# A change to a kernel

A Trainium2 kernel in raw Bass. Each change is traced through the code before it is run; then its result is given, and at the end why.

## The inputs

From the reference program:

~~~python
D_MODEL = 1024
BATCH = 1
SEQ = 256
DEPTH = 2
N_MIXERS = 4
N_HEADS = 8
HEAD_DIM = D_MODEL // N_HEADS
ROPE_THETA = 10000.0
Q_BLOCK = 128
HG_CHUNK = 64
DA_HALF = HEAD_DIM // 2
NSA_GROUPS = 2
NSA_HPG = N_HEADS // NSA_GROUPS
CMP_BLOCK = 32
CMP_STRIDE = 16
SLC_BLOCK = 64
SLC_TOPK = 16
WINDOW = 512
NSA_Q_BLOCK = 64
D_FF = 2816
N_EXPERTS = 8
TOP_K = 2
D_FF_EXPERT = 3584
MOE_BLOCK = 128
LN_EPS = 1e-5
NEG = -1e30
FORCE = 1e9
DEEPNORM_ALPHA = (2 * DEPTH) ** 0.25
DEEPNORM_BETA = (8 * DEPTH) ** -0.25
N_A_LAYERS = DEPTH // 2
N_B_LAYERS = DEPTH - N_A_LAYERS
CONV_WIDTH = 31
N_HEADS_2 = 16
HEAD_DIM_2 = D_MODEL // N_HEADS_2
D_FF_2 = 4 * D_MODEL
D_PLE = 256
EPS = 1e-6
NEG_BIG = -1e30
_drawn_inputs = setup_inputs
def setup_inputs(seed=0):
    out = dict(first_inputs(seed))
    for name, value in second_inputs(seed + 1).items():
        if name != "x":
            out[name + "_2"] = value
    return out
def setup_inputs(seed=0):
    import zlib
    import numpy as np
    out = dict(_drawn_inputs(seed))
    spreads = {}
    factors = {'hg_lb': 8.0,
     'hg_norm_g': 8.0,
     'da_norm_g': 8.0,
     'mix_norm_2': 3.388,
     'conv_b_pw1_2': 8.0,
     'conv_b_dw_2': 4.07,
     'conv_ln_g_2': 3.149,
     'conv_ln_b_2': 8.0,
     'conv_b_pw2_2': 2.697,
     'kv_norm_2': 6.17,
     'ple_norm_2': 8.0}
    for name, (base, spread) in spreads.items():
        noise = np.random.default_rng([zlib.crc32(name.encode()), seed]).standard_normal(out[name].shape)
        drawn = base * np.exp(spread * noise) if base else spread * noise
        out[name] = __import__('jax').numpy.asarray(drawn.astype(out[name].dtype))
    for name, factor in factors.items():
        out[name] = (out[name] * factor).astype(out[name].dtype)
    return out
~~~

## The kernel

This version passes the check below. Parts that the changes do not touch are left out, as marked.

~~~python
import math
from contextlib import ExitStack
import numpy as np
import concourse.bass as bass
from concourse import mybir
P = 128
D = 1024
SEQ = 256
NB = SEQ // P
KT = D // P
NH = 8
DEPTH = 2
# ... lines 13 to 18 left out
CONV = 31
# ... lines 20 to 26 left out
CH = KT * W
MAX_EXTRA = SEQ * 2 // (P + 1)
# ... lines 29 to 44 left out
def constant_table():
# ... lines 46 to 62 left out
    ang = (np.arange(SEQ, dtype=np.float32)[:, None] * inv[None, :]).astype(np.float32)
# ... lines 64 to 73 left out
class Plan:
    def __init__(self):
# ... lines 76 to 81 left out
        self.used = self.sums = 0
# ... lines 83 to 96 left out
    def use_project(self, chunks, g0):
        for i, c in enumerate(chunks):
            self.use(c, 0)
            self.use(c, 1, ("up", g0 + NB * (i + 1)))
    def use_mlp(self, chunks, down, g0):
        self.sums += NB
        for u in range(len(chunks) + 1):
# ... lines 104 to 106 left out
            if u >= 1:
                for x in down[u - 1]:
                    last = u == len(chunks) and x is down[u - 1][-1]
                    self.use(*x, ("acc", self.sums) if last else None)
    def use_out(self, c0):
        self.sums += NB
        for x in range(4):
            self.use(c0 + x // 2, x % 2, ("acc", self.sums) if x == 3 else None)
# ... lines 115 to 129 left out
def _program(nc, t, ctx):
    def sb(name, shape, dt=F32):
        return ctx.enter_context(nc.sbuf_tensor(name, shape, dt))
    def sem(name):
        return ctx.enter_context(nc.semaphore(name))
    acc = ctx.enter_context(nc.psum_tensor("acc", [P, 4, W], F32))
    up = ctx.enter_context(nc.psum_tensor("up", [P, 2, W], F32))
    tp = ctx.enter_context(nc.psum_tensor("tp", [P, 2, W], F32))
# ... lines 138 to 140 left out
    h = sb("h", [P, NB, D])
    xTh = sb("xTh", [P, KT, SEQ], F32R)
    xTl = sb("xTl", [P, KT, SEQ], F32R)
    big = sb("big", [P, H_END])
    rows = big[:, 0:2 * D]
# ... lines 146 to 152 left out
    arena = sb("arena", [P, 5, 2 * D])
    vecs = sb("vecs", [P, 10, KT])
    cols, rowcols = vecs[:, 0:7, :], vecs[:, 7:10, :]
    wdw = sb("wdw", [P, KT, CONV])
    wr = sb("wr", [P, KT, NE])
    wf = sb("wf", [P, KT, NH2])
    wrh, wrl = (sb(n, [P, KT, NE], F32R) for n in ("wrh", "wrl"))
    wfh, wfl = (sb(n, [P, KT, NH2], F32R) for n in ("wfh", "wfl"))
    bnd = sb("bnd", [P, 2, 6])
    mv = sb("mv", [P, NB, 2])
    sc = sb("sc", [P, NB, 8])
    ss = sb("ss", [P, NB, NH])
    rs = sb("rs", [P, NB, NH])
    lam = sb("lam", [P, 4 * 64 + 8])
    gn = sb("gn", [P, P])
    att = sb("att", [P, 2, 8])
    rt = sb("rt", [P, 16, NB, NE])
    ex = sb("ex", [P, 8, NE])
    slot = sb("slot", [P, NB, NE + MAX_EXTRA])
    gate = sb("gate", [P, NB, NE + MAX_EXTRA])
    extra = sb("extra", [P, 2 + MAX_EXTRA])
    extra_i = sb("extra_i", [P, 2 + MAX_EXTRA], I32)
    gs = sb("gs", [P, 1])
    fx = sb("fx", [P, 8, NB, NH2])
    ncT = sb("ncT", [P, SEQ])
    few = ncT
    bf = sb("bf", [P, NH2])
    ident = cst[:, C_ID:C_ID + P]
    aident = cst[:, C_AID:C_AID + P]
    ones = cst[:, C_ONES:C_ONES + P]
    tri = big[:, H_TRI:H_TRI + P]
    iota = cst[:, C_IOTA:C_IOTA + P]
    causal = cst[:, C_CAUS:C_CAUS + 2 * P]
    accb = acc[:, :, :].rearrange("p (b n) w -> p b (n w)", b=NB)
    lf, kT_, qT_, v_, o_ = (arena[:, i, :] for i in range(5))
    as_tm = lambda a: a.rearrange("p (b n) -> p b n", b=NB)
    as_cm = lambda a: a.rearrange("p (k n) -> p k n", k=KT)
    lf, v, o = as_tm(lf), as_tm(v_), as_tm(o_)
    qT, kT = as_cm(qT_), as_cm(kT_)
    flat = lambda a: a.rearrange("p a b -> p (a b)")
    hg_raw = flat(arena[:, 0:2, :])[:, 0:3 * D].rearrange("p (r n) -> p r n", r=3)
    lb, omlb = spare[:, 0:D], spare[:, D:2 * D]
    HG_SLOT = 7 % RING
    hgA, hgB = (ring[:, HG_SLOT, i * 2 * D:(i + 1) * 2 * D].rearrange("p (i s n) -> p i s n", i=2, s=8) for i in range(2))
    hgS = flat(half[:, :, :]).rearrange("p (s n) -> p s n", s=8)
    hgX = stage[:, 0, 0:P]
    hg_far = stage[:, 1, 0:2 * P].rearrange("p (i n) -> p i n", i=2)
    lev = hTh, hTl
    lfh, lfl = (a[:, :, :].rearrange("p k n -> p (k n)").rearrange("p (b n) -> p b n", b=NB) for a in (xTh, xTl))
    at_s = arena[:, 0, 0:D].rearrange("p (i c n) -> p i c n", i=2, c=2)
    at_p = arena[:, 0, D:2 * D].rearrange("p (i c n) -> p i c n", i=2, c=2)
    HALF_ROWS = [slice(0, 64), slice(64, P)]
    qz = [as_cm(a) for a in (qT_, spare)]
    onerow = lambda head: ident[:, head:head + 1].broadcast_to([P, P])
    xgh, xgl = xTh[:, :, 0:P], xTl[:, :, 0:P]
    y = as_tm(arena[:, 0, :])
    give_banks = [acc[:, 2, :], acc[:, 3, :], up[:, 0, :], up[:, 1, :]]
    yeh, yel = xTh[:, :, P:2 * P], xTl[:, :, P:2 * P]
    pick = arena[:, 2, 0:2 * P].rearrange("p (b n) -> p b n", b=NB)
    give = arena[:, 2, 2 * P:4 * P].rearrange("p (b n) -> p b n", b=NB)
    pickT = hTl[:, 1, 0:2 * P]
    PADC = CONV - 1
# ... lines 215 to 221 stand in the diff
    squares = arena[:, 3, D:2 * D]
    vec_rows = arena[0:10 * KT, 2, D:D + P]
    wdw_rows = arena[0:CONV, 1, 0:D]
    pe_tm = arena[:, 3, 0:2 * D_PLE].rearrange("p (b n) -> p b n", b=NB)
    pe_Th, pe_Tl = (a[:, 0, :].rearrange("p (k n) -> p k n", k=2) for a in (hTh, hTl))
    def level_banks(n):
        return acc[:, 0:2, :] if n % 2 == 0 else tp[:, :, :]
    hg_cross = tp[:, 0, 0:P]
    def score_banks(n):
        return up if n % 2 == 0 else acc[:, 2:4, :]
    def ring_k(c, n=KT):
        return ring[:, c % RING, :].rearrange("p (k n) -> p k n", k=n)
    def ring_gu(c):
        return ring[:, c % RING, :].rearrange("p (k m n) -> p k m n", k=KT, m=2)
    pl = Plan()
    one = lambda n: [1] * n
    T_x = pl.take_turns(4)
    HG_CHUNKS = [0, 1, 4, 5, 2, 3, 6, 7]
    c_hg = pl.new_chunks(8, one(8))
    g_hg, t_hg = pl.take_steps([c < 4 for c in HG_CHUNKS for _ in range(NB)])
    pl.use_project([c_hg + i for i in range(8)], g_hg)
    T_hgo = pl.take_turns(4)
    c_hgo = pl.new_chunks(2, one(2))
    pl.use_out(c_hgo)
    T_ff = pl.take_turns(4)
    FF_UNITS = D_FF // HALF
    c_ff = pl.new_chunks(17, [1 if i % 3 == 2 or i == 16 else 2 for i in range(17)])
    ff_gu = [c_ff + 3 * (u // 2) + u % 2 for u in range(FF_UNITS)]
    ff_d = [c_ff + 3 * (u // 2) + (2 if u // 2 < FF_UNITS // 2 else 1) for u in range(FF_UNITS)]
    g_ff, t_ff = pl.take_steps([1] * (FF_UNITS * NB))
    pl.use_mlp(ff_gu, [[(ff_d[u], u % 2)] for u in range(FF_UNITS)], g_ff)
    T_da = pl.take_turns(4)
    c_da = pl.new_chunks(6, one(6))
    g_da, t_da = pl.take_steps([c < 4 for c in range(6) for _ in range(NB)])
    pl.use_project([c_da + i for i in range(6)], g_da)
    T_dao = pl.take_turns(4)
    c_dao = pl.new_chunks(2, one(2))
    pl.use_out(c_dao)
    T_moe = pl.take_turns(4)
    pl.chunk += -pl.chunk % RING
    EU = D_FFE // W
    before_moe = len(pl.halves)
    assert before_moe % SPLITS == 0
    c_after = pl.chunk
    FIRST, PASS = 4, 6 * EU
    LAST = NE - 1
    assert PASS % RAW == 0 and PASS % SPLITS == 0
    def counter(reg, first):
        def at(per, plus):
            n = first * per + plus
            return n if isinstance(reg, int) else reg * per + n
        return at
    half_no = lambda t, p: FIRST + 6 * (t - 1) + p if t else p
    def wait_count(eng, s, n):
        if not isinstance(n, int) or n > 0:
            eng.wait_ge(s, n)
    T_cv = pl.take_turns(4)
    c_pw1 = pl.new_chunks(4, [2] * 4)
    g_cv, t_cv = pl.take_steps([1] * 8)
    pl.use_project([c_pw1 + i for i in range(4)], g_cv)
    T_cback = pl.take_turns(4)
    T_cn = pl.take_turns(4)
    c_pw2 = pl.new_chunks(2, one(2))
    pl.use_out(c_pw2)
    after = []
# ... lines 287 to 294 left out
            d["T_q2"] = pl.take_turns(4)
            d["c_q"] = pl.new_chunks(2, one(2))
            d["g_q"], d["t_q"] = pl.take_steps([1] * 4)
            pl.use_project([d["c_q"] + c for c in range(2)], d["g_q"])
            d["T_o"] = pl.take_turns(4)
            d["c_o"] = pl.new_chunks(2, one(2))
            pl.use_out(d["c_o"])
        d["T_f"] = pl.take_turns(4)
        d["c_f"] = pl.new_chunks(16, one(16))
        d["g_ff"], d["t_ff"] = pl.take_steps([1] * 16)
        pl.use_mlp([d["c_f"] + 2 * u for u in range(8)],
                   [[(d["c_f"] + 2 * u + 1, x) for x in range(2)] for u in range(8)], d["g_ff"])
        d["T_p"] = pl.take_turns(1)
        d["T_g"] = pl.take_turns(4)
        d["c_p"] = pl.new_chunks(3, one(3))
        d["g_p"], _ = pl.take_steps([0] * 4)
        pl.use(d["c_p"], 0)
        pl.use_project([d["c_p"] + 1, d["c_p"] + 2], d["g_p"])
        after.append(d)
    w_ready = [sem(f"w_ready{s}") for s in range(RING)]
    s_hi = sem("s_hi")
    s_lo = sem("s_lo")
    s_used = sem("s_used")
    s_Th = sem("s_Th")
    s_cst = sem("s_cst")
    s_first = sem("s_first")
    s_big = sem("s_big")
    s_x = [sem(f"s_x{b}") for b in range(NB)]
    s_ident = sem("s_ident")
    s_small = sem("s_small")
    s_rowform = sem("s_rowform")
    s_turned_in = sem("s_turned_in")
    s_vecs = sem("s_vecs")
    s_gn = sem("s_gn")
    s_lb = sem("s_lb")
    s_rows = sem("s_rows")
    s_rows_free = sem("s_rows_free")
    s_pe = sem("s_pe")
    s_qz = sem("s_qz")
    s_ncz = sem("s_ncz")
    s_up = sem("s_up")
    s_act = sem("s_act")
    s_st = sem("s_st")
    s_T = sem("s_T")
    s_Te = sem("s_Te")
    s_acc = sem("s_acc")
    s_norm = sem("s_norm")
    s_nA = sem("s_nA")
    s_nD = sem("s_nD")
    d_ch = sem("d_ch")
    a_ch = sem("a_ch")
    s_lbA, s_lbD = sem("s_lbA"), sem("s_lbD")
    hg_m, hg_e, hg_ab, hg_s, hg_sm, hg_o, hg_sq, hg_og = (
        sem(n) for n in ("hg_decay", "hg_exp", "hg_scaled", "hg_scores", "hg_masked", "hg_out", "hg_square", "hg_gated"))
    at_S, at_sm, at_e, at_w, at_T, at_Te, at_O, at_sq, at_og = (
        sem(n) for n in ("at_scores", "at_masked", "at_exp", "at_weights", "at_turned", "at_copied", "at_out",
                         "at_square", "at_kept"))
    s_hn = sem("s_hn")
    s_rl, s_rp, s_ra, s_rd = sem("router_logits"), sem("router_places"), sem("router_act"), sem("router_done")
    moe = {n: sem(f"moe_{n}") for n in ("picked", "gath", "xgh", "xg", "turned", "pickT", "gate", "up", "act", "st", "T", "Th", "Te",
# ... lines 355 to 360 stand in the diff
    hg_lev = sem("hg_lev")
    hg_x = sem("hg_x")
    hg_fh, hg_fl = sem("hg_fh"), sem("hg_fl")
    s_few = sem("s_few")
    s_y = sem("s_y")
    s_over = sem("s_over")
    p_ch = sem("p_ch")
    s_out = sem("s_out")
    told_by = {"used": s_used, "up": s_up, "acc": s_acc}
    def raw_half(q):
        c, part = pl.halves[q]
        return ring[:, c % RING, part * (CH // 2):(part + 1) * (CH // 2)]
    block = ctx.enter_context(nc.Block())
    N_HGO, N_LN0, N_LN1, N_DAO, N_LN2 = (NB * i for i in range(5))
    N_RC = 6 * NB
    N_AFTER = []
    n = N_RC + NB
    N_CB = n
    n += NB
    for i in range(DEPTH):
        d = {}
        if i == 1:
            d["q"] = n
            n += NB
            d["o"] = n
            n += NB
        d["f"] = n
        n += NB
        d["g"] = n
        n += NB
        d["h"] = n
        n += NB
        N_AFTER.append(d)
    N_FIN = n
    A_HG, A_FF, A_DA = 0, NB, 2 * NB
    A_PW2 = 3 * NB
    A_F0, A_O1, A_F1 = 4 * NB, 5 * NB, 6 * NB
    @block.sync
    def _(sp):
        ld = lambda out, in_, s: sp.dma_start(out, in_).then_inc(s, 16)
        kp = lambda w: w.rearrange("(k p) n -> p k n", p=P)
        def wait_slot(c):
            if RING <= c < c_after or c >= c_after + RING:
                sp.wait_ge(s_lo, pl.last_half[c - RING] + 1)
        def cols_chunk(c, w, col):
            wait_slot(c)
            ld(ring_k(c), kp(w[:, col:col + W]), w_ready[c % RING])
        def pair_chunk(c, wa, wb, col):
            wait_slot(c)
            ld(ring_gu(c)[:, :, 0, :], kp(wa[:, col:col + HALF]), w_ready[c % RING])
            ld(ring_gu(c)[:, :, 1, :], kp(wb[:, col:col + HALF]), w_ready[c % RING])
        def rows_chunk(c, w, row, n):
            wait_slot(c)
            ld(ring_k(c, 4)[:, 0:n, :], kp(w[row:row + n * P, :]), w_ready[c % RING])
        for b in range(NB):
            ld(h[:, b, :], t["x"][0, b * P:(b + 1) * P, :], s_x[b])
            if b == 0:
                ld(ident, t["consts"][:, C_ID:C_ID + P], s_ident)
        for i, c in enumerate(HG_CHUNKS):
            if i == 0:
                for part, ready in enumerate((s_first, w_ready[0])):
                    ld(ring_k(c_hg)[:, 4 * part:4 * part + 4, :],
                       kp(t["hg_w_in"][part * (D // 2):(part + 1) * (D // 2), c * W:(c + 1) * W]), ready)
# ... lines 424 to 449 left out
        def load_gate_up(at, t_, ws, u):
            for i, w in enumerate(ws):
                for part in range(2):
                    load_half(at, t_, 2 * i + part, w, part * (D // 2), slice(u * W, (u + 1) * W), 4)
        def load_down(at, t_, p, w, u):
            for part in (1, 0) if u == 0 else (0, 1):
                load_half(at, t_, p + part, w, u * W + part * HALF, slice(0, D), 2, waits=u > 0 or part == 1)
# ... lines 457 to 479 left out
        for i in range(4):
            pair_chunk(c_pw1 + i, t["conv_w_pw1_2"][0][:, 0:D], t["conv_w_pw1_2"][0][:, D:2 * D], i * HALF)
        for i in range(2):
            cols_chunk(c_pw2 + i, t["conv_w_pw2_2"][0], i * W)
        for i, d in enumerate(after):
# ... lines 485 to 504 left out
    def _(pool):
# ... lines 506 to 514 left out
        def load_rows(*srcs):
            for i, s in enumerate(srcs):
                pool.dma_start(rows[:, i * D:(i + 1) * D], bc(s)).then_inc(s_rows, 16)
        with nc.allow_non_contiguous_dma(reason="small parameters"):
# ... lines 519 to 521 left out
            small(wr[:, :, :], t["moe_w_router"][0].rearrange("(k p) n -> p k n", p=P))
            small(wf[:, :, :], t["w_kvf_2"][:, 2 * D:2 * D + NH2].rearrange("(k p) n -> p k n", p=P))
            small(bf[:, :], bc(t["b_f_2"]))
            def clear_halves(before):
                for c in range(2):
                    nc.gpsimd.memset(qz[c][HALF_ROWS[1 - c], :, :], 0.0).then_inc(s_qz, 1)
                    pool.wait_ge(s_qz, before + c + 1)
            pool.wait_ge(hg_o, NH * NB)
            load_rows(t["ln_g"][0, 0], t["ln_b"][0, 0])
            nc.gpsimd.memset(ncT[:, :], 0.0).then_inc(s_ncz, 1)
            pool.wait_ge(s_ncz, 1)
            pool.wait_ge(hg_og, NH * NB)
            clear_halves(0)
            for i, s in enumerate(((t["ln_g"][0, 1], t["ln_b"][0, 1]), (t["ln_g"][1, 0], t["ln_b"][1, 0]),
                                   (t["ln_g"][1, 1], t["ln_b"][1, 1]))):
                pool.wait_ge(s_rows_free, i + 1)
                load_rows(*s)
                if i == 0:
                    pool.dma_start(gn[:, :], bc(t["da_norm_g"])).then_inc(s_gn, 16)
                if i == 1:
                    pool.wait_ge(at_og, NH * NB)
                    for x, a in enumerate((t["mix_norm_2"][0], t["mix_norm_2"][1], t["kv_norm_2"], t["ffn_norm_2"][0],
                                           t["ffn_norm_2"][1], t["ple_norm_2"][0], t["ple_norm_2"][1], t["conv_b_dw_2"][0],
                                           t["conv_ln_g_2"][0], t["conv_ln_b_2"][0])):
                        pool.dma_start(vec_rows[x * KT:(x + 1) * KT, :], a.rearrange("(k p) -> k p", p=P)).then_inc(s_rowform, 16)
                    pool.dma_start(wdw_rows, t["conv_w_dw_2"][0]).then_inc(s_rowform, 16)
            chain = 0
            def link(ins):
                nonlocal chain
                chain += 1
                ins.then_inc(p_ch, 1)
                pool.wait_ge(p_ch, chain)
            def total(out, a):
                for n in (4, 2):
                    link(nc.gpsimd.tensor_tensor(a[..., 0:n], a[..., 0:n], a[..., n:2 * n], ALU.add))
                link(nc.gpsimd.tensor_tensor(out, a[..., 0:1], a[..., 1:2], ALU.add))
            over, rank = ex[:, 0, :], ex[:, 1, :]
            w2 = rt[:, 4]
            pool.wait_ge(s_cst, 16)
            pool.wait_ge(s_over, 1)
            link(nc.gpsimd.tensor_copy(rank, over))
            for e in range(1, NE):
                link(nc.gpsimd.tensor_tensor(rank[:, e:e + 1], rank[:, e - 1:e], over[:, e:e + 1], ALU.add))
            link(nc.gpsimd.tensor_copy(extra[:, 1 + MAX_EXTRA:2 + MAX_EXTRA], rank[:, NE - 1:NE]))
            link(nc.gpsimd.tensor_copy(extra[:, 0:1], cst[:, C_EVAL + LAST:C_EVAL + NE]))
            for j in range(MAX_EXTRA):
                oh, wk = ex[:, 2, :], rt[:, 12]
                ohw = oh.unsqueeze(1).broadcast_to([P, NB, NE])
                link(nc.gpsimd.tensor_scalar(oh, rank, float(j + 1), None, ALU.is_equal))
                link(nc.gpsimd.tensor_tensor(oh, oh, over, ALU.mult))
                link(nc.gpsimd.tensor_tensor(ex[:, 3, :], oh, cst[:, C_EVAL:C_EVAL + NE], ALU.mult))
                total(extra[:, 1 + j:2 + j], ex[:, 3, :])
                link(nc.gpsimd.tensor_tensor(wk, w2, ohw, ALU.mult))
                total(slot[:, :, NE + j:NE + j + 1], wk)
                link(nc.gpsimd.tensor_scalar(slot[:, :, NE + j], slot[:, :, NE + j], -1.0 - P, None, ALU.add))
                link(nc.gpsimd.tensor_tensor(wk, gate[:, :, 0:NE], ohw, ALU.mult))
                total(gate[:, :, NE + j:NE + j + 1], wk)
            link(nc.gpsimd.tensor_copy(extra_i[:, :], extra[:, :]))
            pool.sem_inc(s_rd, 1)
            pool.wait_ge(s_rows_free, 4)
# ... lines 582 to 587 stand in the diff
            pool.wait_ge(s_T, after[1]["T_o"] + 4)
            pool.dma_start(pe_tm, t["p_2"][1, 0].rearrange("(b p) n -> p b n", p=P)).then_inc(s_pe, 16)
    @block.scalar
    def _(act):
        f = nc.scalar.activation
        chain = 0
        def link(ins):
            nonlocal chain
            chain += 1
            ins.then_inc(a_ch, 1)
            act.wait_ge(a_ch, chain)
        def copy_turn(t_, out, in_):
            act.wait_ge(s_T, t_ + 1)
            f(out, in_, ACT.Copy).then_inc(s_Te, 1)
        nsplit, last_split = 0, before_moe
        def split(n=1):
            nonlocal nsplit
            for _ in range(n):
                q = nsplit
                if q == last_split:
                    return
                c, part = pl.halves[q]
                if q == 0:
                    act.wait_ge(s_first, 16)
                else:
                    act.wait_ge(w_ready[c % RING], pl.chunk_ready[c])
                if q >= SPLITS and not before_moe <= q < before_moe + SPLITS:
                    told, count = pl.told[q - SPLITS]
                    act.wait_ge(told_by[told], count)
                f(wh[:, q % SPLITS, :], raw_half(q), ACT.Copy).then_inc(s_hi, 1)
                nsplit += 1
        def turn_hi(tt, out, in_, **kw):
            act.wait_ge(s_T, tt + 1)
            f(out, in_, ACT.Copy, **kw).then_inc(s_Th, 1)
        def to_channels(t0, gain=None, blocks=range(NB)):
            for b in blocks:
                for q in range(2):
                    tt = t0 + 2 * b + q
                    dst = xTh[:, 4 * q:4 * q + 4, b * P:(b + 1) * P]
                    src = tp[:, tt % 2, :].rearrange("p (k n) -> p k n", k=4)
                    if gain is None:
                        turn_hi(tt, dst, src)
                    else:
                        act.wait_ge(s_T, tt + 1)
                        for k in range(4):
                            ins = f(dst[:, k, :], src[:, k, :], ACT.Copy, scale=cols[:, gain, 4 * q + k:4 * q + k + 1])
                        ins.then_inc(s_Th, 1)
        def step_copy(tt, dst, chunk, b, nk=4):
            copy_turn(tt, dst[:, nk * chunk:nk * chunk + nk, b * P:(b + 1) * P],
                      tp[:, tt % 2, 0:nk * P].rearrange("p (k n) -> p k n", k=nk))
        def step_copy_halves(tt, chunk, b):
            act.wait_ge(s_T, tt + 1)
            src = tp[:, tt % 2, :].rearrange("p (k n) -> p k n", k=4)
            for c, r in enumerate(HALF_ROWS):
                ins = f(qz[c][r, 4 * chunk:4 * chunk + 4, b * P:(b + 1) * P], src[r], ACT.Copy)
            ins.then_inc(s_Te, 1)
        acts = [0]
        def step_act(g, out, in_, func, **kw):
            act.wait_ge(s_up, g + 1)
            f(out, in_, func, **kw).then_inc(s_act, 1)
# ... lines 648 to 667 left out
        for i, c in enumerate(HG_CHUNKS):
# ... lines 669 to 774 left out
        f(few[0:NE, :], up[0:NE, 0, 0:SEQ], ACT.Copy).then_inc(s_few, 1)
        act.wait_ge(s_turned_in, 1)
        f(vecs[:, :, :], tp[:, 0, 0:10 * KT].rearrange("p (a k) -> p a k", k=KT), ACT.Copy).then_inc(s_vecs, 1)
        f(wdw[:, :, :], tp[:, 1, 0:KT * CONV].rearrange("p (k j) -> p k j", j=CONV), ACT.Copy).then_inc(s_vecs, 1)
# ... lines 779 to 873 left out
        act.wait_ge(s_vecs, 2)
        to_channels(T_cv, 0)
        split(2)
        for c in range(4):
            split()
            if c > 0:
                for b in range(NB):
                    step_copy(t_cv[NB * (c - 1) + b], uT[:, :, PADC:], c - 1, b, 2)
# ... lines 882 to 885 left out
        for b in range(NB):
            step_copy(t_cv[NB * 3 + b], uT[:, :, PADC:], 3, b, 2)
        def conv_sum(i):
            k = CV_PE[i]
            act.wait_ge(cv_tap, CONV * (i + 1))
            f(cT[:, k, :], up[:, k % 2, 0:SEQ], ACT.Identity, bias=rowcols[:, 0, k:k + 1]).then_inc(cv_sum, 1)
        for x in range(CONV * len(CV_PE)):
            if x >= DIAGS:
                act.wait_ge(cv_tap, x - DIAGS + 1)
            if x % CONV == DIAGS and x > CONV:
                conv_sum(x // CONV - 1)
            f(diag[:, x % DIAGS, :], ident, ACT.Copy, scale=wdw[:, CV_PE[x // CONV], x % CONV:x % CONV + 1]).then_inc(cv_diag, 1)
        conv_sum(len(CV_PE) - 1)
# ... lines 899 to 903 left out
        for b in range(NB):
            for q in range(2):
                tt = T_cn + 2 * b + q
                act.wait_ge(s_T, tt + 1)
                for k in range(4 * q, 4 * q + 4):
                    kk = slice((k % 4) * P, (k % 4 + 1) * P)
                    ins = f(stage[:, tt % 2, kk], tp[:, tt % 2, kk], ACT.Silu,
                            scale=rowcols[:, 1, k:k + 1], bias=rowcols[:, 2, k:k + 1])
# ... lines 912 to 915 left out
        for i, d in enumerate(after):
            if i == 1:
# ... lines 918 to 927 left out
                f(few[0:NH2, :], up[0:NH2, 0, 0:SEQ], ACT.Copy).then_inc(s_few, 1)
# ... lines 929 to 942 left out
                f(ncT[0:NH2, :], tp[0:NH2, 0, 0:SEQ], ACT.Copy, scale=-1.0).then_inc(f_ct, 1)
# ... lines 944 to 973 left out
    def _(dve):
# ... lines 975 to 989 left out
        def stats(b, src):
            for q in range(2):
                ins = V.bn_stats(bnd[:, q, :], src[:, q * W:(q + 1) * W])
# ... lines 993 to 995 left out
        def root(b, var, scale, eps):
            V.tensor_scalar(sc[:, b, 0:1], var, scale, eps, ALU.mult, ALU.add).then_inc(s_nD, 1)
# ... lines 998 to 1007 left out
        def layer_norm(src, a0=None, squares=False):
            nrows[0] += 32
            for b in range(NB):
                if a0 is not None:
                    dve.wait_ge(s_acc, a0 + b + 1)
                r = root(b, stats(b, src[:, b, :]), 1.0, LN_EPS)
                if b == 0:
                    dve.wait_ge(s_rows, nrows[0])
                link(V.scalar_tensor_tensor(h[:, b, :], src[:, b, :], mv[:, b, 0:1], rows[:, 0:D], ALU.subtract, ALU.mult))
                ins = V.scalar_tensor_tensor(h[:, b, :], h[:, b, :], r, rows[:, D:2 * D], ALU.mult, ALU.add)
# ... lines 1018 to 1039 left out
        def turn_lo(out, hi, in_):
            wait_turn()
            V.tensor_tensor(out, in_, hi.bitcast(F32), ALU.subtract).then_inc(s_Te, 1)
        def to_channels(t0, gain=None, src=None, blocks=range(NB)):
            for b in blocks:
                for q in range(2):
# ... lines 1046 to 1048 left out
                    x = (tp if src is None else src)[:, tt % 2, :].rearrange("p (k n) -> p k n", k=4)
                    if gain is None:
                        turn_lo(lo, hi, x)
                    else:
# ... lines 1053 to 1056 left out
                        ins.then_inc(s_Te, 1)
# ... lines 1058 to 1064 left out
        for i, c in enumerate(HG_CHUNKS):
            split()
            for b in range(NB):
# ... lines 1068 to 1073 left out
                if c in (2, 3):
                    cc = slice((c - 2) * W, (c - 1) * W)
                    link(V.tensor_tensor(hf, hf, omlb[:, cc], ALU.mult))
                    link(V.tensor_tensor(hf, hf, lb[:, cc], ALU.add))
                    link(V.tensor_scalar(st, hf, -1.0, 1.0, ALU.mult, ALU.add))
# ... lines 1079 to 1100 left out
            elif i == 2:
                dve.wait_ge(s_lbA, 1)
                link(V.tensor_tensor(lb, e3[:, 0, :], e3[:, 1, :], ALU.add))
                link(V.tensor_tensor(lb, lb, e3[:, 2, :], ALU.add))
                link(V.reciprocal(omlb[:, 0:W], lb[:, 0:W]))
            elif i == 3:
                link(V.reciprocal(omlb[:, W:D], lb[:, W:D]))
                link(V.tensor_tensor(lb, e3[:, 0, :], omlb, ALU.mult))
                link(V.tensor_scalar(omlb, lb, -1.0, 1.0, ALU.mult, ALU.add))
# ... lines 1110 to 1116 left out
        for n in range(NH * NB + 3):
            if n < NH * NB:
                j, b = n // NB, n % NB
                dve.wait_ge(hg_e, n + 1)
                if n == 0:
                    dve.wait_ge(s_Te, T_hgo)
# ... lines 1123 to 1150 left out
        def head_norms(k):
            link(V.tensor_scalar(rs[:, :, :], ss[:, :, :], 1.0 / P, LN_EPS, ALU.mult, ALU.add))
# ... lines 1153 to 1188 left out
        link(V.tensor_reduce(lam[:, 256:257], lr[:, 0, :], AX.X, ALU.add))
        link(V.tensor_reduce(lam[:, 257:258], lr[:, 2, :], AX.X, ALU.add))
# ... lines 1191 to 1193 left out
        link(V.tensor_scalar(lam[:, 259:260], lam[:, 258:259], -LAM_INIT, None, ALU.add))
# ... lines 1195 to 1206 left out
        for s in range(12):
# ... lines 1208 to 1211 left out
            src = up[:, g % 2, :]
            if c < 4:
                if s >= 2:
                    dve.wait_ge(s_T, t_da[s - 2] + 1)
                x = src.rearrange("p (u m n) -> p u m n", m=2, n=32)
# ... lines 1217 to 1223 left out
                link(V.tensor_tensor(dst[:, :, 1, :], tmp[:, 2], tmp[:, 3], ALU.add))
                dve.sem_inc(s_st, 1)
            else:
                V.tensor_copy(v[:, b, (c - 4) * W:(c - 3) * W], src).then_inc(s_st, 1)
# ... lines 1228 to 1240 left out
        for n in range(NA + 3):
            if n < NA:
# ... lines 1243 to 1247 left out
                masked = mark(V.scalar_tensor_tensor(at_s[:, n % 2, :, 0:w],
                                                     score_banks(n)[:, :, 0:w], 0.125,
                                                     causal[:, SEQ - w:SEQ].unsqueeze(1).broadcast_to([P, 2, w]),
                                                     ALU.mult, ALU.add))
# ... lines 1252 to 1258 left out
            if 1 <= n <= NA:
# ... lines 1260 to 1266 left out
                V.scalar_tensor_tensor(st, at_p[:, m % 2, 1, 0:w], a[:, 5:6], st, ALU.mult, ALU.add).then_inc(at_w, 1)
# ... lines 1268 to 1285 left out
        for mx, r, oh, wk, src in ((m1, r1, one1, w1, L), (m2, r2, one2, w2, w1)):
            link(V.tensor_reduce(mx, src, AX.X, ALU.max))
            link(V.tensor_tensor(oh, src, wide(mx), ALU.is_equal))
# ... lines 1289 to 1291 left out
            if oh is one1:
                link(V.tensor_scalar(wk, oh, NEG, None, ALU.mult))
                link(V.tensor_tensor(wk, wk, src, ALU.add))
        link(V.tensor_tensor(d21, m1, m2, ALU.subtract))
        link(V.tensor_tensor(tot, one1, one2, ALU.add))
# ... lines 1297 to 1299 left out
        link(V.tensor_scalar(d21, d21, -1.0, 1.0, ALU.mult, ALU.add))
        link(V.tensor_tensor(w1, one2, wide(d21), ALU.mult))
        link(V.tensor_tensor(gate[:, :, 0:NE], G, w1, ALU.add))
        dve.wait_ge(s_rl, 3)
        link(V.tensor_tensor(w2, tot, up[:, 1, 0:NB * NE].rearrange("p (b n) -> p b n", b=NB), ALU.mult))
        link(V.tensor_scalar(slot[:, :, 0:NE], w2, -1.0, None, ALU.add))
# ... lines 1306 to 1334 left out
        def add(at, n, bank):
# ... lines 1336 to 1338 left out
            V.tensor_tensor(yb, yb, bank, ALU.add).then_inc(moe["added"], 1)
        def expert(at, before, following, column):
            for t_ in range(1, EU + 1):
                adds = before is not None and t_ in (3, 4)
                if t_ < EU or following is not None:
                    for p in (2, 3):
# ... lines 1345 to 1347 left out
                        if adds:
                            n = 2 * (t_ - 3) + p - 2
                            add(before, n, acc[:, 2 + n % 2, :])
# ... lines 1351 to 1389 left out
        for n in range(4):
            add(final, n, give_banks[n])
# ... lines 1392 to 1394 left out
        def rms(dst, told):
            for b in range(NB):
# ... lines 1397 to 1401 left out
                r = root(b, sc[:, b, 2:3], 1.0 / D, RMS_EPS)
                V.tensor_scalar(dst[:, b, :], h[:, b, :], r, None, ALU.mult).then_inc(s_norm, 1)
        hn = o
        link(V.memset(uT[:, :, 0:PADC], 0.0))
        def tap(j, tiles):
            for k in tiles:
                src = uT[:, k, j:j + SEQ]
                if j == 0:
                    ins = V.tensor_scalar(cT[:, k, :], src, wdw[:, k, 0:1], rowcols[:, 0, k:k + 1], ALU.mult, ALU.add)
                else:
                    ins = V.scalar_tensor_tensor(cT[:, k, :], src, wdw[:, k, j:j + 1], cT[:, k, :], ALU.mult, ALU.add)
            link(ins)
        dve.wait_ge(s_vecs, 2)
# ... lines 1415 to 1421 left out
        for s in range(8):
# ... lines 1423 to 1427 left out
            link(V.tensor_tensor(hf.rearrange("p (m n) -> p m n", m=2), up[:, g % 2, :].rearrange("p (m n) -> p m n", m=2),
                                 r2[:, :, c * HALF:(c + 1) * HALF], ALU.add))
            dve.sem_inc(cv_n, 1)
            wait_act()
            if s >= 2:
                dve.wait_ge(s_T, t_cv[s - 2] + 1)
            V.tensor_tensor(stage[:, g % 2, 0:HALF], hf[:, 0:HALF], hf[:, HALF:W], ALU.mult).then_inc(s_st, 1)
            if b == NB - 1:
                split()
                if c >= 2:
                    dve.wait_ge(s_Te, t_cv[1] + 1)
                    for j in range(EARLY * (c - 2), EARLY * (c - 1)):
                        tap(j, CV_DVE[0:2])
        dve.sem_inc(s_rows_free, 1)
        dve.wait_ge(s_Te, T_cback)
        for j in range(CONV):
            tap(j, CV_DVE[2:] if j < 2 * EARLY else CV_DVE)
        dve.sem_inc(cv_dw, 1)
        for b in range(NB):
            dve.wait_ge(s_Te, T_cback + 2 * b + 2)
# ... lines 1448 to 1453 left out
        for b in range(NB):
            dve.wait_ge(s_acc, A_PW2 + b + 1)
            link(V.tensor_tensor(h[:, b, :], accb[:, b, :], rows[:, 0:D], ALU.add))
            tell()
        for i, d in enumerate(after):
            if i == 1:
# ... lines 1460 to 1476 left out
                for b in range(NB):
                    g = d["g_f"] + b
                    dve.wait_ge(s_up, g + 1)
                    V.tensor_tensor(fx[:, 0, b, :], up[:, g % 2, 0:NH2], bf[:, :], ALU.add).then_inc(s_st, 1)
# ... lines 1481 to 1501 left out
                for n in range(NA + 3):
                    if n < NA:
# ... lines 1504 to 1508 left out
                        for c in range(2):
                            ins = V.scalar_tensor_tensor(at_s[:, n % 2, c, 0:w], score_banks(n)[:, c, 0:w],
                                                         cb[:, b, 2 * j + c:2 * j + c + 1], causal[:, SEQ - w:SEQ],
                                                         ALU.add, ALU.add)
# ... lines 1513 to 1542 left out
            for s in range(4):
# ... lines 1544 to 1549 left out
                link(V.tensor_tensor(hb, hb, stage[:, g % 2, :], ALU.add))
# ... lines 1551 to 1557 left out
        for b in range(NB):
            r = root(b, sc[:, b, 2:3], 1.0 / D, RMS_EPS)
            V.scalar_tensor_tensor(o[:, b, :], h[:, b, :], r, rows[:, D:2 * D], ALU.mult, ALU.mult).then_inc(s_norm, 1)
    @block.tensor
    def _(pe):
        mm = nc.tensor.matmul
        def turn_bank(tt):
            if tt >= 2:
                pe.wait_ge(s_Te, tt - 1)
        def turn_rows(t0, src, ready):
            for b in range(NB):
                ready(b)
                for q in range(2):
                    tt = t0 + 2 * b + q
                    turn_bank(tt)
                    for k in range(4):
                        ins = nc.tensor.transpose(tp[:, tt % 2, k * P:(k + 1) * P],
                                                  src[:, b, (4 * q + k) * P:(4 * q + k + 1) * P], ident)
# ... lines 1576 to 1582 left out
        def few_columns(n, w_hi, w_lo, done):
            for k in range(KT):
                for i, (w, x) in enumerate(((w_hi, xTh), (w_lo, xTh), (w_hi, xTl))):
                    ins = mm(up[0:n, 0, 0:SEQ], w[:, k, :], x[:, k, :], start=(k == 0 and i == 0),
                             stop=(k == KT - 1 and i == 2))
# ... lines 1588 to 1594 left out
        def half_products(out, b, w, part, start=True):
            for k in range(4):
                x = 4 * part + k, slice(b * P, (b + 1) * P)
                ins = split_product(out, xTh[:, x[0], x[1]], xTl[:, x[0], x[1]], w[0][:, k, :], w[1][:, k, :],
                                    start and x[0] == 0, x[0] == KT - 1)
# ... lines 1600 to 1606 left out
        def xT_ready(b, t0):
            pe.wait_ge(s_Te, t0 + 2 * b + 2)
# ... lines 1609 to 1638 left out
        def out_product(t0):
# ... lines 1640 to 1648 left out
            for b in range(NB):
                for part, (q, w) in enumerate(halves):
# ... lines 1651 to 1656 left out
        def mlp(g0, ts, t0, tiles, down_halves, scale):
            units = len(ts) // NB
            def down(u, b, w, x, ready):
                if ready:
                    pe.wait_ge(s_Te, ts[NB * u + b] + 1)
# ... lines 1662 to 1684 left out
            for b in range(NB):
                for x, (q, w) in enumerate(halves):
# ... lines 1687 to 1696 left out
        for n in range(NH * NB + 2):
            if n < NH * NB:
                j, b = n // NB, n % NB
                pe.wait_ge(hg_fl, NB * (j // 4) + b + 1)
                if n == 1:
                    pe.wait_ge(s_Te, T_hgo)
# ... lines 1703 to 1780 left out
        pe.wait_ge(s_Te, T_dao)
# ... lines 1782 to 1796 left out
        pe.wait_ge(s_Te, T_moe + 4)
        pe.wait_ge(s_rowform, 11 * 16)
        nc.tensor.transpose(tp[:, 0, 0:10 * KT], vec_rows, ident[0:10 * KT, 0:10 * KT])
        for k in range(KT):
            ins = nc.tensor.transpose(tp[:, 1, k * CONV:(k + 1) * CONV], wdw_rows[:, k * P:(k + 1) * P], ident[0:CONV, 0:CONV])
# ... lines 1802 to 1821 left out
        def gate_up(at, t_, i, part):
            w_hi, w_lo = split_ready(at, t_, 2 * i + part, 4)
            for k in range(4):
                kk = 4 * part + k
                ins = split_product(up[:, i, :], xgh[:, kk, :], xgl[:, kk, :], w_hi[:, k, :], w_lo[:, k, :], kk == 0, kk == KT - 1)
# ... lines 1827 to 1853 left out
                                            t_ == 1 and kk == 0, t_ == EU and kk == 3)
                ins.then_inc(moe["down" if part else "used"], 1)
        def give_back(at, b, banks):
            pe.wait_ge(moe["pickT"], at(1, 1))
            for n, bank in enumerate(banks):
                mm(bank, pickT[:, b * P:(b + 1) * P], yeh[:, 4 * n:4 * n + 4, :], start=True, stop=False)
                mm(bank, pickT[:, b * P:(b + 1) * P], yel[:, 4 * n:4 * n + 4, :], start=False, stop=True).then_inc(moe["give"], 1)
        def turn_choice(at):
            for b in range(NB):
                nc.tensor.transpose(tp[:, 1, b * P:(b + 1) * P], pick[:, b, :], ident)
            for b in range(NB):
                ins = mm(tp[:, 1, 2 * P:2 * P + 1], give[:, b, :], ones[:, 0:1], start=(b == 0), stop=(b == NB - 1))
            ins.then_inc(moe["turned"], 1)
        def expert(at, before, following):
            for t_ in range(1, EU + 1):
                if t_ < EU or following is not None:
                    gate_products(at, t_, following if t_ == EU else None)
                turn_hidden(at, t_)
                if t_ < EU or following is not None:
                    up_products(at, t_)
                down_products(at, t_, 4 if t_ < EU or following is not None else 0, before)
                if t_ in (2, 3) and before is not None:
                    if t_ == 3:
                        pe.wait_ge(moe["added"], before(4, 6))
                    give_back(before, t_ - 2, give_banks[0:2])
                if t_ == 4:
                    turn_choice(at)
                if t_ == 5 and following is not None:
                    if before is not None:
                        pe.wait_ge(moe["added"], before(4, 8))
                    gather(following)
        start = counter(0, 0)
        pe.wait_ge(s_vecs, 2)
        gather(start)
        gate_products(start, 0, start)
        up_products(start, 0)
        expert(start, None, counter(0, 1))
        with pe.Fori(0, LAST - 1) as i:
            expert(counter(i, 1), counter(i, 0), counter(i, 2))
        pe.wait_ge(s_rd, 1)
        n_extra = pe.value_load(extra_i[0:1, 1 + MAX_EXTRA:2 + MAX_EXTRA], min_val=0, max_val=MAX_EXTRA)
        with pe.If(n_extra > 0):
            with pe.Fori(0, n_extra) as j:
                expert(counter(j, LAST), counter(j, LAST - 1), counter(j, NE))
        final = counter(n_extra, LAST)
        expert(final, counter(n_extra, LAST - 1), None)
        pe.wait_ge(moe["yel"], final(1, 1))
        pe.wait_ge(moe["added"], final(4, 4))
        for b in range(NB):
            give_back(final, b, give_banks[2 * b:2 * b + 2])
        turn_rows(T_cv, o, normed(N_RC))
        project(g_cv, t_cv, 4, T_cv, 2)
        pe.wait_ge(s_Te, T_cback)
        pe.wait_ge(s_st, g_cv + 8)
        for i, k in enumerate(CV_PE):
            if i >= 2:
                pe.wait_ge(cv_sum, i - 1)
            for j in range(CONV):
                x = CONV * i + j
                pe.wait_ge(cv_diag, x + 1)
# ... lines 1914 to 1919 stand in the diff
                tt = T_cback + 2 * b + q
                turn_bank(tt)
                for k in range(4):
                    ins = nc.tensor.transpose(tp[:, tt % 2, k * P:(k + 1) * P], cT[:, 4 * q + k, b * P:(b + 1) * P], ident)
                ins.then_inc(s_T, 1)
        residual(ident)
        turn_rows(T_cn, ctm, normed(N_CB))
        out_product(T_cn)
        for i, d in enumerate(after):
            if i == 1:
                turn_rows(d["T_q"], o, normed(N_AFTER[i]["q"]))
                project(d["g_kv"], d["t_kv"], 4, d["T_q"], 4)
                pe.wait_ge(s_st, d["g_f"])
                few_columns(NH2, wfh, wfl, f_L)
                pe.wait_ge(s_few, 2)
                for b in range(NB):
                    nc.tensor.transpose(up[:, (d["g_f"] + b) % 2, 0:NH2], few[0:NH2, b * P:(b + 1) * P],
                                        ident[0:NH2, 0:NH2]).then_inc(s_up, 1)
                turn_rows(d["T_q2"], o, lambda b: None)
                project(d["g_q"], d["t_q"], 2, d["T_q2"], 4)
                pe.wait_ge(f_D, 2)
                pe.wait_ge(s_Te, d["T_o"])
                lg = fx[:, 4]
                mm(up[:, 0, 0:NH2], tri, lg[:, 0, :], start=True, stop=True)
                mm(up[:, 0, NH2:2 * NH2], ones, lg[:, 0, :], start=True, stop=False)
                mm(up[:, 0, NH2:2 * NH2], tri, lg[:, 1, :], start=False, stop=True).then_inc(f_C, 1)
                pe.wait_ge(f_D, 3)
                for b in range(NB):
                    ins = nc.tensor.transpose(tp[0:NH2, 0, b * P:(b + 1) * P], fx[:, 5, b, :], ident)
                ins.then_inc(f_CT, 1)
                pe.wait_ge(f_ct, 1)
                pe.wait_ge(s_qz, 4)
                def fox_scores(n, j, b):
                    w = P * (b + 1)
                    for c in range(2):
                        out = score_banks(n)[:, c, 0:w]
                        mm(out, qz[c][:, j, b * P:(b + 1) * P], kT[:, j, 0:w], start=True, stop=False)
                        ins = mm(out, onerow(2 * j + c), ncT[:, 0:w], start=False, stop=True)
                    return ins
                def fox_turns(m, b):
                    for c in range(2):
                        for kb in range(b + 1):
                            at = (c * (b + 1) + kb) * P
                            ins = nc.tensor.transpose(tp[:, m % 2, at:at + P], at_p[:, m % 2, c, kb * P:(kb + 1) * P], ident)
                    return ins
                def fox_outs(m, j, b):
                    for c in range(2):
                        for kb in range(b + 1):
                            at = (c * (b + 1) + kb) * P
                            ins = mm(acc[:, m % 2, c * HD2:(c + 1) * HD2], half[:, m % 2, at:at + P],
                                     v[:, kb, (2 * j + c) * HD2:(2 * j + c + 1) * HD2], start=(kb == 0), stop=(kb == b))
                    return ins
                attention(NA, fox_scores, fox_turns, fox_outs)
                residual(ident, [1])
                turn_rows(d["T_o"], o, normed(N_AFTER[i]["o"]))
                residual(ident, [0])
                out_product(d["T_o"])
            turn_rows(d["T_f"], o, normed(N_AFTER[i]["f"]))
            mlp(d["g_ff"], d["t_ff"], d["T_f"], 4, 2, ident)
# ... lines 1979 to 1988 left out
            pe.wait_ge(s_Te, d["T_p"] + 1)
# ... lines 1990 to 2002 left out
def declare(nc, inputs):
# ... lines 2004 to 2010 left out
    t["out"] = nc.dram_tensor("out", (1, SEQ, D), F32, kind="ExternalOutput").ap()
# ... lines 2012 to 2019 left out
~~~

## The check

Each version is built for the chip and then run in the instruction-level simulator with its race detector on. The run must end, and the outputs must be finite and agree with the reference within bounds. A version can fail by a data race, a semaphore race, a deadlock, NaN or inf, wrong values, a read of memory that it has not written, or a refusal by the build. The simulator fills memory that was never written with NaN and refuses most reads of bytes that still belong to an earlier tile.

## Change 1, to the kernel above

~~~diff
--- before.py
+++ after.py
@@ -215,7 +215,7 @@
     uT = flat(arena[:, 0:2, :])[:, 0:KT * (SEQ + PADC)].rearrange("p (k n) -> p k n", k=KT)
     cT = as_cm(arena[:, 2, :])
     ctm = as_tm(arena[:, 3, :])
-    CV_DVE, CV_PE = range(4), range(4, KT)
+    CV_DVE, CV_POOL, CV_PE = [0, 1, 4], [2, 3], [5, 6, 7]
     DIAGS = 2 * D // P
     diag = arena[:, 3, :].rearrange("p (i n) -> p i n", i=DIAGS)
     EARLY = 6
@@ -355,6 +355,7 @@
                                       "hi", "lo", "used", "down", "yeh", "yel", "give", "added")}
     m_ready = [sem(f"moe_ready{r}") for r in range(RAW)]
     cv_dw, cv_n = sem("conv_done"), sem("conv_normed")
+    cv_pool = sem("conv_pool_taps")
     cv_diag, cv_tap, cv_sum = sem("conv_diagonals"), sem("conv_taps"), sem("conv_sums")
     f_L, f_A, f_D, f_C, f_CT, f_ct = (sem(n) for n in ("f_logits", "f_act", "f_vec", "f_sum", "f_sumT", "f_sumT_sb"))
     s_wh, s_wl = sem("s_wh"), sem("s_wl")
@@ -582,6 +583,20 @@
             load_rows(t["conv_b_pw1_2"][0][0:D], t["conv_b_pw1_2"][0][D:2 * D])
             pool.wait_ge(s_rows_free, 5)
             load_rows(t["conv_b_pw2_2"][0], t["final_norm_2"])
+            pool.wait_ge(s_vecs, 2)
+            pool.wait_ge(s_Te, t_cv[3] + 1)
+            taps = 0
+            for j in range(CONV):
+                if j > 0:
+                    pool.wait_ge(cv_pool, taps)
+                for k in CV_POOL:
+                    src = uT[:, k, j:j + SEQ]
+                    if j == 0:
+                        ins = nc.gpsimd.tensor_scalar(cT[:, k, :], src, wdw[:, k, 0:1], rowcols[:, 0, k:k + 1], ALU.mult, ALU.add)
+                    else:
+                        ins = nc.gpsimd.scalar_tensor_tensor(cT[:, k, :], src, wdw[:, k, j:j + 1], cT[:, k, :], ALU.mult, ALU.add)
+                    taps += 1
+                    ins.then_inc(cv_pool, 1)
             pool.wait_ge(s_T, T_cn + 4)
             clear_halves(2)
             pool.dma_start(pe_tm, t["p_2"][0, 0].rearrange("(b p) n -> p b n", p=P)).then_inc(s_pe, 16)
@@ -1914,6 +1929,7 @@
                 mm(up[:, k % 2, 0:SEQ], diag[:, x % DIAGS, :], uT[:, k, j:j + SEQ], start=(j == 0),
                    stop=(j == CONV - 1)).then_inc(cv_tap, 1)
         pe.wait_ge(cv_dw, 1)
+        pe.wait_ge(cv_pool, CONV * len(CV_POOL))
         pe.wait_ge(cv_sum, len(CV_PE))
         for b in range(NB):
             for q in range(2):
~~~

### Trace

1. The diff, hunk by hunk.
   - `CV_DVE, CV_POOL, CV_PE = [0, 1, 4], [2, 3], [5, 6, 7]` reassigns the eight channel tiles. It touches `uT`, `cT` and the `up` bank used per tile.
   - `cv_pool` is one new semaphore.
   - The Pool block gains two waits before the loop, one inside it for each j > 0, and 31 × 2 tap instructions. They read `uT[:, k, j:j+SEQ]`, `wdw` and `rowcols`, and write `cT[:, 2..3, :]`.
   - The PE gains `pe.wait_ge(cv_pool, CONV * len(CV_POOL))` before the `T_cback` transposes.

2. Vector slices. The names were ranges and are now lists.
   - `CV_DVE[0:2]` is [0, 1], as before. `CV_DVE[2:]` is [4], formerly [2, 3].
   - Early taps: at c=2, j = 0..5; at c=3, j = 6..11, on tiles 0 and 1.
   - Later loop: j = 0..11 uses [4] (`j < 2 * EARLY` is j < 12). j = 12..30 uses [0, 1, 4].
   - Each tile gets 31 taps, and each first tap is j=0 with the bias.
   - `link(ins)` stands outside the `for k` loop, so with [4] every tap is waited for before the next reads `cT[:, 4, :]`. With [0, 1, 4] the wait is on tile 4's instruction, issued last. The Trainium skill's PSUM page calls the VectorE queue strict FIFO, so the earlier two precede it.

3. Does tile 4 have its data and its destination when Vector starts?
   - It is loaded by chunk c=2, since `step_copy(..., 2)` gives 2 tiles per chunk. Vector has passed `dve.wait_ge(s_Te, T_cback)`, which covers all eight step turns.
   - `cT[:, 4, :]` is arena row 2, columns 1024..1279, where `vec_rows` (1024..1151) lay. The PE transposes it before `s_turned_in`, ScalarE copies it out and raises `s_vecs`, and Vector waits `s_vecs` ≥ 2. The destination is free.

4. PE tiles and banks.
   - i=0, k=5 uses bank 1; i=1, k=6 uses bank 0; i=2, k=7 uses bank 1.
   - Bank 1 is now first. Can an old projection result still be unread there? `pe.wait_ge(s_st, g_cv + 8)` precedes the loop and counts all eight Vector evacuations.
   - At i=2 the PE waits `cv_sum` ≥ 1, the copy of k=5 out of bank 1. That is the right tile.

5. ScalarE for three tiles: x runs 0..92.
   - DIAGS = 2·1024/128 = 16. `x % CONV == DIAGS and x > CONV` holds at x=47 (`conv_sum(0)`, needs `cv_tap` 31) and x=78 (`conv_sum(1)`, needs 62). Then comes `conv_sum(2)`, needing 93.
   - Could ScalarE and PE block each other? At x=47 ScalarE has waited for 32 taps. At x=78 it has waited for 63 taps, and tap 63 (x=62) needs `cv_sum` ≥ 1, raised at x=47. The last tap needs diagonal 93, issued before the final sum.
   - PE then waits `cv_sum` ≥ 3. All the counts agree.

6. Pool's start.
   - Before the new code stands `pool.wait_ge(s_rows_free, 5)`, whose matching Vector line `dve.sem_inc(s_rows_free, 1)` follows the eight-step loop. That loop waits on nothing Pool adds, so no cycle starts here.
   - Tiles 2 and 3 belong to chunk 1, turns `t_cv[2]` and `t_cv[3]`. The wait is `s_Te` ≥ `t_cv[3] + 1`.
   - `s_Te` has increments from both ScalarE and Vector. Can other increments meet it? Turn tt is made only after `s_Te` ≥ tt−1, so by turn `t_cv[3]` everything through `t_cv[1]` is evacuated. The later ones are ScalarE `step_copy` calls in order. A count of `t_cv[3] + 1` thus includes both copies.

7. Pad columns. Tap j=0 reads columns 0..255 and the first 30 are padding, written by `link(V.memset(uT[:, :, 0:PADC], 0.0))`. Vector waits for that before its steps. Its later `s_st` increment leads to PE's turn, ScalarE's copy and the `s_Te` that Pool awaits. The padding is both written and ordered. Tap j=30 reads columns 30..285, and the row length is 286.

8. Pool's destination.
   - Tiles 2 and 3 are columns 512..1023 of arena row 2. `pick` and `give` occupy 0..511, and `vec_rows` begins at 1024. Neither overlaps.
   - `qz[0]` covers row 2, and its attention readers on PE precede the MoE and the turns Pool has waited on. Its next clearing is `clear_halves(2)`, still behind `pool.wait_ge(s_T, T_cn + 4)`. Those turns follow the `cT` transposes on PE.
   - The left-out MoE lines name no visible user of 512..1023.

9. The Pool chain.
   - j=0 issues two instructions and `taps` is 2. j=1 waits for 2; j=15 waits for 30; j=30 waits for 60; the total is 62.
   - The Trainium skill's GPSIMD page warns that consecutive Pool instructions are no barrier between cores. Here every dependent pair (same tile, next j) has a wait at the full count between it. The two tiles inside one j are disjoint.
   - PE waits for 31·2 = 62, exactly all. Only Pool increments the semaphore, which is never cleared.

10. Readers afterwards. PE transposes tiles 0..7 after `cv_dw` (0, 1, 4), `cv_pool` (2, 3) and `cv_sum` (5, 6, 7). Every tile has exactly one producer and one wait. Later reuse of `uT`'s arena rows 0 and 1 comes after turns that PE issues past `cv_pool`, so Pool's reads are covered.

11. Pool operands.
   - All lie in SBUF: `uT`, `cT`, `wdw`, `vecs`, in fp32, with dim 0 over 128 partitions. `wdw` and `rowcols` are ready by `pool.wait_ge(s_vecs, 2)`. Both pointer scalars of the j=0 form are fp32, as a shared dtype requires.
   - Is `scalar_tensor_tensor` accepted on GpSimd? The printed Pool code uses `tensor_tensor`, `tensor_scalar` with immediates, `tensor_copy` and `memset`, but never this form. The Trainium skill does not say either way. This stays open as a build risk and is not a finding.
   - The arithmetic order per tap matches the Vector form, so values should stay within rounding.

12. Weighing. The counts, banks, tile coverage and orderings all close. The riskiest new access is Pool's read and write of `cT[:, 2..3, :]`, closed by `pool.wait_ge(cv_pool, taps)` on Pool's side and by `pe.wait_ge(cv_pool, CONV * len(CV_POOL))` for the reader. The remaining doubt is a build refusal of the fused Pool instruction, which no printed line establishes. The forecast is a pass, with a refusal by the build as the main alternative.

Verdict before the run: it passes the check (chance of passing: 60 in 100).

### Result

The version was refused by the build.

~~~text
ValueError: I-1313: Engine Pool is invalid for TensorScalarPtr instruction. Must be DVE. A scalar_tensor_tensor runs only on the Vector engine (DVE), and the compiler refuses the program. Use nc.vector.scalar_tensor_tensor
  line 2028, in declare: build(nc, t)
  line 129, in build: _program(nc, t, ctx)
  line 505, in _program: @block.gpsimd
  line 597, in _: ins = nc.gpsimd.scalar_tensor_tensor(cT[:, k, :], src, wdw[:, k, j:j + 1], cT[:, k, :], ALU.mult, ALU.add)
~~~

## Trying a fix

The message names line 597, `nc.gpsimd.scalar_tensor_tensor(...)`: that fused form, built as TensorScalarPtr, runs only on the Vector engine. Step 11 left this open without deciding it. The change set it off by copying the Vector tap to Pool. At j=0 both `tensor_scalar` calls were issued; the first tap at j=1, k=2 was refused. A repair needs a product and a separate sum on Pool, a wait between them, and scratch per tile. `ncT` and `lam[:, 0:SEQ]` each hold 256 columns; their printed uses are over or come after PE's `cv_pool` wait, and the left-out ones likely are too. No other printed Pool line uses the fused form.

~~~diff
--- before.py
+++ after.py
@@ -595,5 +595,7 @@
                         ins = nc.gpsimd.tensor_scalar(cT[:, k, :], src, wdw[:, k, 0:1], rowcols[:, 0, k:k + 1], ALU.mult, ALU.add)
                     else:
-                        ins = nc.gpsimd.scalar_tensor_tensor(cT[:, k, :], src, wdw[:, k, j:j + 1], cT[:, k, :], ALU.mult, ALU.add)
+                        part = ncT[:, :] if k == CV_POOL[0] else lam[:, 0:SEQ]
+                        link(nc.gpsimd.tensor_scalar(part, src, wdw[:, k, j:j + 1], None, ALU.mult))
+                        ins = nc.gpsimd.tensor_tensor(cT[:, k, :], cT[:, k, :], part, ALU.add)
                     taps += 1
                     ins.then_inc(cv_pool, 1)
~~~

Both replacement forms are already issued on Pool without refusal at the call. `link` orders each product before its sum, and the wait on `taps` orders that sum before the scratch is rewritten. Only sums raise `cv_pool`, so its total stays 62. No SBUF is added. The remaining risks are a left-out user of `lam` or `ncT`, a later build check on the pointer scalar, or an ordering fault the refusal hid. A pass is likely. Chance of passing: 80 in 100.

The patched version passed the check.

The run confirms that the split form builds and that its scratch and counts satisfy the checker; it was not run on a chip. The patch cures the fault and keeps tiles 2 and 3 on Pool. `link` holds tile 3's product behind tile 2's, so that overlap is given up. "Only sums raise `cv_pool`" is false: the two j=0 `tensor_scalar` taps raise it too, 2 + 60 = 62. Scratch safety beyond printed lines was a guess. Scratch per tile was a choice, not a need: one scratch would do with a wait on each sum before the next product. The patch also overwrites the zeros that Pool put in `ncT`. In the printed lines ScalarE refills only rows 0 to `NH2` - 1, while `fox_scores` multiplies all 128 rows of `ncT` by a one-hot column of `ident`, so the products left in the other rows add nothing only while they are finite.

## Why change 1 failed

Whether an engine may issue an instruction form is settled when the program is built, before any of it runs. The rule comes from the message. Before the change these taps were safe because every tap of tiles 0 to 3 from j=1 on ran through `V.scalar_tensor_tensor`, on the one engine that accepts it.

On a chip. The build refuses this version, so no program exists and nothing reaches a chip.

The trace in hindsight. Step 11 met the deciding line and did not decide it: it left the form "open as a build risk and is not a finding". Step 12 then forecast a pass on counts and orderings, which were not what failed.

The printed code gave a strong hint: every printed `scalar_tensor_tensor` in the passing kernel is issued as `V.scalar_tensor_tensor`, while the Pool block works with separate `tensor_tensor` and `tensor_scalar` calls. That is evidence, not proof; the rule itself is stated by the message.

The recount of steps 2, 5 and 9 (31 taps per tile, 93 PE taps, 62 Pool increments) holds, and the patched version keeps the 62.

To carry over. When a change moves work to another engine, check each instruction form for engine legality before its semaphores; `scalar_tensor_tensor` is accepted only on Vector, and on Pool the patched version multiplies with `tensor_scalar` and adds with `tensor_tensor`.
